# Attention scores: forget-gate bias folded into a 67-row matmul, causal mask moved to the vector reduction, and query/key weights kept in one pair of tiles

A Trainium2 kernel in Tile, reviewed for correctness before it was run.

## The reference

~~~python
import math
import jax, jax.numpy as jnp
from jax import lax
import numpy as np
D_MODEL = 1024
BATCH = 1
SEQ = 1024
DEPTH = 1
FOX_HEAD_DIM = 64
FOX_HEADS = (D_MODEL // 2) // FOX_HEAD_DIM
FOX_WIDTH = FOX_HEADS * FOX_HEAD_DIM
RET_HEAD_DIM = 128
RET_HEADS = (D_MODEL - FOX_WIDTH) // RET_HEAD_DIM
RET_WIDTH = RET_HEADS * RET_HEAD_DIM
MIX_WIDTH = FOX_WIDTH + RET_WIDTH
D_FF = 256 * int(math.ceil(8 * D_MODEL / 3 / 256))
CONV_WIDTH = 3
Q_BLOCK = 128
RET_CHUNK = 128
ROPE_BASE = 10000.0
LN_EPS = 1e-5
GN_EPS = 1e-6
ALPHA = (2 * DEPTH) ** 0.25
BETA = (8 * DEPTH) ** -0.25
IN_SIZES = [FOX_WIDTH, FOX_WIDTH, FOX_WIDTH, FOX_HEADS,
            RET_WIDTH, RET_WIDTH, RET_WIDTH, RET_WIDTH]
IN_COLS = sum(IN_SIZES)
IN_SPLITS = [int(v) for v in np.cumsum(IN_SIZES)[:-1]]
kernel_name = "fox_retnet_hymba_deepnorm_adaln_layer"
def layer_norm(x, g, b):
    xf = x.astype(jnp.float32)
    mu = jnp.mean(xf, axis=-1, keepdims=True)
    var = jnp.mean(jnp.square(xf - mu), axis=-1, keepdims=True)
    y = (xf - mu) * lax.rsqrt(var + LN_EPS)
    return (y * g + b).astype(x.dtype)
def forgetting_attention(q, k, v, log_f):
    B, S, H, Dh = q.shape
    nb = S // Q_BLOCK
    scale = Dh ** -0.5
    cum = jnp.cumsum(log_f.astype(jnp.float32), axis=1).transpose(0, 2, 1)
    kh = k.transpose(0, 2, 1, 3)
    vh = v.transpose(0, 2, 1, 3)
    qb = q.reshape(B, nb, Q_BLOCK, H, Dh).transpose(1, 0, 3, 2, 4)
    cb = cum.reshape(B, H, nb, Q_BLOCK).transpose(2, 0, 1, 3)
    key_pos = jnp.arange(S)
    def block(args):
        qi, ci, start = args
        s = jnp.einsum('bhqd,bhkd->bhqk', qi, kh,
                       preferred_element_type=jnp.float32) * scale
        s = s + ci[..., None] - cum[:, :, None, :]
        q_pos = start + jnp.arange(Q_BLOCK)
        s = jnp.where(key_pos[None, :] <= q_pos[:, None], s, -jnp.inf)
        p = jax.nn.softmax(s, axis=-1)
        return jnp.einsum('bhqk,bhkd->bhqd', p.astype(vh.dtype), vh)
    out = lax.map(block, (qb, cb, jnp.arange(nb) * Q_BLOCK))
    return out.transpose(1, 0, 3, 2, 4).reshape(B, S, H * Dh)
def rotate_half(x):
    x1, x2 = jnp.split(x, 2, axis=-1)
    return jnp.concatenate([-x2, x1], axis=-1)
def retention(q, k, v, g):
    B, S, H, dk = q.shape
    dv = v.shape[-1]
    C = RET_CHUNK
    nc = S // C
    dt = q.dtype
    pos = jnp.arange(S, dtype=jnp.float32)
    inv_freq = ROPE_BASE ** (-jnp.arange(0, dk, 2, dtype=jnp.float32) / dk)
    ang = pos[:, None] * inv_freq[None, :]
    ang = jnp.concatenate([ang, ang], axis=-1)
    cos = jnp.cos(ang)[None, :, None, :].astype(dt)
    sin = jnp.sin(ang)[None, :, None, :].astype(dt)
    q = q * cos + rotate_half(q) * sin
    k = (k * cos + rotate_half(k) * sin) * (dk ** -0.5)
    log_gamma = jnp.log1p(-jnp.exp2(-5.0 - jnp.arange(H, dtype=jnp.float32)))
    idx = jnp.arange(C, dtype=jnp.float32)
    diff = idx[:, None] - idx[None, :]
    inner = jnp.where(diff[None] >= 0,
                      jnp.exp(jnp.maximum(diff, 0.0)[None] * log_gamma[:, None, None]),
                      0.0).astype(dt)
    xi = jnp.exp((idx[None, :] + 1.0) * log_gamma[:, None]).astype(dt)
    zeta = jnp.exp((C - 1.0 - idx[None, :]) * log_gamma[:, None]).astype(dt)
    g_chunk = jnp.exp(C * log_gamma).astype(dt)
    def to_chunks(t):
        return t.reshape(B, nc, C, H, t.shape[-1]).transpose(1, 0, 3, 2, 4)
    qc, kc, vc = to_chunks(q), to_chunks(k), to_chunks(v)
    def step(R, xs):
        qi, ki, vi = xs
        s = jnp.einsum('bhnd,bhmd->bhnm', qi, ki) * inner[None]
        o = (jnp.einsum('bhnm,bhmv->bhnv', s, vi)
             + jnp.einsum('bhnd,bhdv->bhnv', qi, R) * xi[None, :, :, None])
        R = (R * g_chunk[None, :, None, None]
             + jnp.einsum('bhmd,bhmv->bhdv', ki * zeta[None, :, :, None], vi))
        return R, o
    R0 = jnp.zeros((B, H, dk, dv), dt)
    _, o = lax.scan(step, R0, (qc, kc, vc))
    o = o.transpose(1, 0, 3, 2, 4).reshape(B, S, H, dv)
    of = o.astype(jnp.float32)
    mu = jnp.mean(of, axis=-1, keepdims=True)
    var = jnp.mean(jnp.square(of - mu), axis=-1, keepdims=True)
    o = ((of - mu) * lax.rsqrt(var + GN_EPS)).astype(dt).reshape(B, S, H * dv)
    return jax.nn.silu(g) * o
def causal_depthwise_conv(u, w, b):
    S = u.shape[1]
    up = jnp.pad(u, ((0, 0), (CONV_WIDTH - 1, 0), (0, 0)))
    y = b
    for i in range(CONV_WIDTH):
        y = y + up[:, i:i + S, :] * w[i]
    return y
def setup_inputs(seed: int = 0) -> dict:
    key = jax.random.key(seed)
    ks = jax.random.split(key, 16)
    f32 = jnp.float32
    x = jax.random.normal(ks[0], (BATCH, SEQ, D_MODEL), f32)
    c = jax.random.normal(ks[1], (BATCH, D_MODEL), f32)
    w_ada = jax.random.normal(ks[2], (DEPTH, D_MODEL, 6 * D_MODEL), f32) * D_MODEL ** -0.5
    b_ada = 0.01 * jax.random.normal(ks[3], (DEPTH, 6 * D_MODEL), f32)
    col_scale = np.ones((IN_COLS,), np.float32)
    fv0 = 2 * FOX_WIDTH
    col_scale[fv0:fv0 + FOX_WIDTH] = BETA
    rv0 = 3 * FOX_WIDTH + FOX_HEADS + 2 * RET_WIDTH
    col_scale[rv0:rv0 + RET_WIDTH] = BETA
    w_in = (jax.random.normal(ks[4], (DEPTH, D_MODEL, IN_COLS), f32)
            * D_MODEL ** -0.5 * jnp.asarray(col_scale))
    b_f = 2.0 + 0.1 * jax.random.normal(ks[5], (DEPTH, FOX_HEADS), f32)
    w_out = jax.random.normal(ks[6], (DEPTH, MIX_WIDTH, D_MODEL), f32) * MIX_WIDTH ** -0.5 * BETA
    ln1_g = 1.0 + 0.02 * jax.random.normal(ks[7], (DEPTH, D_MODEL), f32)
    ln1_b = 0.02 * jax.random.normal(ks[8], (DEPTH, D_MODEL), f32)
    w_up = jax.random.normal(ks[9], (DEPTH, D_MODEL, 2 * D_FF), f32) * D_MODEL ** -0.5 * BETA
    conv_w = jax.random.normal(ks[10], (DEPTH, CONV_WIDTH, 2 * D_FF), f32) * CONV_WIDTH ** -0.5
    conv_b = 0.02 * jax.random.normal(ks[11], (DEPTH, 2 * D_FF), f32)
    w_down = jax.random.normal(ks[12], (DEPTH, D_FF, D_MODEL), f32) * D_FF ** -0.5 * BETA
    ln2_g = 1.0 + 0.02 * jax.random.normal(ks[13], (DEPTH, D_MODEL), f32)
    ln2_b = 0.02 * jax.random.normal(ks[14], (DEPTH, D_MODEL), f32)
    return {"x": x, "c": c, "w_ada": w_ada, "b_ada": b_ada, "w_in": w_in,
            "b_f": b_f, "w_out": w_out, "ln1_g": ln1_g, "ln1_b": ln1_b,
            "w_up": w_up, "conv_w": conv_w, "conv_b": conv_b, "w_down": w_down,
            "ln2_g": ln2_g, "ln2_b": ln2_b}
def reference(x, c, w_ada, b_ada, w_in, b_f, w_out, ln1_g, ln1_b,
              w_up, conv_w, conv_b, w_down, ln2_g, ln2_b):
    B, S, D = x.shape
    for l in range(DEPTH):
        mod = jax.nn.silu(c) @ w_ada[l] + b_ada[l]
        sh1, sc1, g1, sh2, sc2, g2 = jnp.split(mod[:, None, :], 6, axis=-1)
        h = x * (1.0 + sc1) + sh1
        proj = h @ w_in[l]
        fq, fk, fv, ff, rq, rk, rv, rg = jnp.split(proj, IN_SPLITS, axis=-1)
        log_f = jax.nn.log_sigmoid(ff + b_f[l])
        fox = forgetting_attention(
            fq.reshape(B, S, FOX_HEADS, FOX_HEAD_DIM),
            fk.reshape(B, S, FOX_HEADS, FOX_HEAD_DIM),
            fv.reshape(B, S, FOX_HEADS, FOX_HEAD_DIM), log_f)
        ret = retention(
            rq.reshape(B, S, RET_HEADS, RET_HEAD_DIM),
            rk.reshape(B, S, RET_HEADS, RET_HEAD_DIM),
            rv.reshape(B, S, RET_HEADS, RET_HEAD_DIM), rg)
        mix = jnp.concatenate([fox, ret], axis=-1) @ w_out[l]
        x = layer_norm(ALPHA * x + g1 * mix, ln1_g[l], ln1_b[l])
        h = x * (1.0 + sc2) + sh2
        u = causal_depthwise_conv(h @ w_up[l], conv_w[l], conv_b[l])
        a, bv = jnp.split(u, 2, axis=-1)
        y = (jax.nn.gelu(a, approximate=False) * bv) @ w_down[l]
        x = layer_norm(ALPHA * x + g2 * y, ln2_g[l], ln2_b[l])
    return x
_drawn_inputs = setup_inputs
def setup_inputs(seed=0):
    import zlib
    import numpy as np
    out = dict(_drawn_inputs(seed))
    spreads = {}
    factors = {'b_ada': 8.0,
     'b_f': 64.0,
     'ln1_g': 7.872,
     'ln1_b': 8.283,
     'conv_b': 8.0,
     'ln2_g': 7.517,
     'ln2_b': 7.871}
    for name, (base, spread) in spreads.items():
        noise = np.random.default_rng([zlib.crc32(name.encode()), seed]).standard_normal(out[name].shape)
        drawn = base * np.exp(spread * noise) if base else spread * noise
        out[name] = __import__('jax').numpy.asarray(drawn.astype(out[name].dtype))
    for name, factor in factors.items():
        out[name] = (out[name] * factor).astype(out[name].dtype)
    return out
~~~

## The kernel before

This version passed the check below.

Parts that the change does not touch are left out, as marked.

~~~python
from contextlib import ExitStack
import concourse.bass as bass
import concourse.tile as tile
from concourse import mybir
from concourse.masks import make_identity
from concourse._compat import with_exitstack
F32 = mybir.dt.float32
F32R = mybir.dt.float32r
BF16 = mybir.dt.bfloat16
I32 = mybir.dt.int32
AF = mybir.ActivationFunctionType
ALU = mybir.AluOpType
P = 128
S = 1024
D = 1024
NT = S // P
ND = D // P
FH = 8
RH = 4
DFF = 2816
NFF = DFF // P
ALPHA = 2.0 ** 0.25
LN_EPS = 1e-5
GN_EPS = 1e-6
BIG = 1e30
@with_exitstack
def kernel_body(
    ctx: ExitStack,
    tc: tile.TileContext,
    x: bass.AP,
    xT: bass.AP,
    cT: bass.AP,
    ada1: bass.AP,
    ada2: bass.AP,
    b_cols: bass.AP,
    w_ret: bass.AP,
    w_v: bass.AP,
    b_f: bass.AP,
    w_qk: bass.AP,
    w_out: bass.AP,
    ln1_cols: bass.AP,
    ln_rows: bass.AP,
    w_up: bass.AP,
    conv: bass.AP,
    w_down: bass.AP,
    trig: bass.AP,
    decay: bass.AP,
    rcols: bass.AP,
    out: bass.AP,
):
    nc = tc.nc
    PS = bass.MemoryType.PSUM
    gp = ctx.enter_context(tc.tile_pool(name="gp", bufs=1))
    cp = ctx.enter_context(tc.tile_pool(name="cp", bufs=1))
    sp = ctx.enter_context(tc.tile_pool(name="sp", bufs=1))
    dp = ctx.enter_context(tc.tile_pool(name="dp", bufs=1, space=bass.MemoryType.DRAM))
    NB = {"H": 16, "VM": 10, "R": 4, "X": 16, "S": 3, "T": 4}
    def slot(tag, shape, dtype, name, padded=None):
        return gp.tile(shape, dtype, tag=tag, bufs=NB[tag], name=name, padded_shape=padded)
    def tmp(shape, dtype, name):
        return sp.tile(shape, dtype, tag="T", bufs=4, name=name, padded_shape=[P, 512])
    def small(shape, name):
        return sp.tile(shape, F32, tag="s", bufs=24, name=name)
    def f(ap):
        return ap.bitcast(F32)
    ident = cp.tile([P, P], F32, tag="ident", name="ident")
    make_identity(nc, ident)
    identb = cp.tile([P, P], BF16, tag="identb", name="identb")
    nc.vector.tensor_copy(identb, ident)
    epsc = cp.tile([P, 1], F32, tag="epsc", name="epsc")
    nc.vector.memset(epsc, LN_EPS)
    ones = cp.tile([P, P], F32, tag="ones", name="ones")
    nc.vector.memset(ones, 1.0)
    maskb = cp.tile([P, P], BF16, tag="maskb", name="maskb")
    nc.gpsimd.memset(maskb, 0.0)
    nc.gpsimd.affine_select(
        out=maskb, in_=maskb, pattern=[[-1, P]], compare_op=ALU.is_ge,
        fill=BIG, base=0, channel_multiplier=1,
    )
    tri = cp.tile([P, P], F32, tag="tri", name="tri")
    nc.gpsimd.memset(tri, 1.0)
    nc.gpsimd.affine_select(
        out=tri, in_=tri, pattern=[[1, P]], compare_op=ALU.is_ge,
        fill=0.0, base=0, channel_multiplier=-1,
    )
    cs = cp.tile([P, ND], F32, tag="cs", name="cs")
    nc.sync.dma_start(cs, cT)
    bcol = cp.tile([P, 6, ND], F32, tag="bcol", name="bcol")
    nc.sync.dma_start(bcol, b_cols)
    cse = small([P, ND], "cse")
    nc.scalar.activation(cse, cs, AF.Exp, scale=-1.0)
    nc.vector.tensor_scalar(out=cse, in0=cse, scalar1=1.0, scalar2=None, op0=ALU.add)
    nc.vector.reciprocal(cse, cse)
    nc.vector.tensor_tensor(out=cs, in0=cs, in1=cse, op=ALU.mult)
    mod2 = cp.tile([P, 2, ND], F32, tag="mod2", name="mod2")
    def root_seed(y, t, tensor_scalar):
        tensor_scalar(out=y.bitcast(I32), in0=t.bitcast(I32), scalar1=-0.5,
                      scalar2=float(0x5F3759DF), op0=ALU.mult, op1=ALU.add)
    def root_step(y, t, w, n, tensor_scalar, tensor_tensor):
        if n == 1:
            nc.vector.scalar_tensor_tensor(
                out=w, in0=y, scalar=t, in1=y, op0=ALU.mult, op1=ALU.mult
            )
# ... lines 104 to 113 left out
    ps = ctx.enter_context(tc.tile_pool(name="ps", bufs=1, space=PS))
    def bank2(name):
        return ps.tile([P, 1024], F32, tag="A", bufs=2, name=name)
    def bank(name):
        return ps.tile([P, 512], F32, tag="B", bufs=4, name=name)
    def bcast_rows(src, n):
        return bass.AP(tensor=src.tensor, offset=src.offset, ap=[[0, P], [1, n]])
    order = {}
    def queued(key, fn, *args, **kw):
# ... lines 123 to 127 left out
    gates = dp.tile([2, D], F32, tag="gates", name="gates")
    gcol = cp.tile([P, 2, ND], F32, tag="gcol", name="gcol")
    csb = slot("VM", [P, D], F32, "csb")
    def row_sum(a, sl, out, first, by=None):
        by = csb[:, sl] if by is None else by
        return dict(out=a[:, sl], in0=a[:, sl], in1=by, scale=1.0, scalar=first,
                    op0=ALU.mult, op1=ALU.add, accum_out=out)
    def mod_part(m, j, a):
        out = mod2[:, m, j:j + 1] if m < 2 else gcol[:, m - 2, j:j + 1]
        queued("DVE", nc.vector.tensor_tensor_reduce,
               **row_sum(a, slice(0, D), out, bcol[:, 2 + m, j:j + 1]))
    hhi, hlo = [], []
    def ret_w(h, j, raw):
        tag = "X" if h % 2 == 0 else "VM"
        w = slot(tag, [P, 2, 512], F32R, f"wr{h}_{j}")
        nc.scalar.copy(w[:, 0, :], raw)
        nc.gpsimd.tensor_tensor(out=w[:, 1, :], in0=raw, in1=f(w[:, 0, :]), op=ALU.subtract)
        return w
    def ret_load(h, j, ws):
# ... lines 147 to 149 left out
        ws.append(ret_w(h, j + 1, raw[:, 1, :]))
    def three(pt, ahi, alo, whi, wlo, start, stop, mm=nc.tensor.matmul):
        mm(pt, ahi, whi, start=start, stop=False)
        mm(pt, ahi, wlo, start=False, stop=False)
        mm(pt, alo, whi, start=False, stop=stop)
    def in_turn(*args, **kw):
        queued("PE", nc.tensor.matmul, *args, **kw)
    def vec(fn, **kw):
        return queued("DVE", fn, **kw)
# ... lines 159 to 162 left out
    def turn(*args):
        queued("PE", nc.tensor.transpose, *args)
    blk = tc.block(name='r', schedule_with_timeline_sim=True)
    blk.__enter__()
    csp = [bank2(f"csp{q}")[:, :512] for q in range(2)]
# ... lines 168 to 171 left out
    mod1 = cp.tile([P, ND, 2], F32, tag="mod1", name="mod1")
    hs = {}
    def ret_consts():
        tr = slot("S", [P, 2, NT, 64], F32, "trig")
        queued("SP", nc.sync.dma_start, tr, trig)
        rc = cp.tile([P, 3, RH], F32, tag="rc", name="rc")
# ... lines 178 to 182 left out
        bfb = cp.tile([P, FH], F32, tag="bfb", name="bfb")
        queued("SP", nc.sync.dma_start, bfb, bcast_rows(b_f, FH))
        lnc = cp.tile([P, 2, ND], F32, tag="lnc", name="lnc")
        queued("SP", nc.sync.dma_start, lnc, ln1_cols)
        cw = cp.tile([P, 2 * NFF, 4], F32, tag="cw", name="cw")
        return tr, dec, rc, bfb, lnc, cw
    def h_cuts(j):
        return [slice(0, 512), slice(512, S)] if j == 0 else [slice(0, S)]
    def h_load(j):
        if j >= ND:
# ... lines 193 to 311 left out
    mixR = dp.tile([RH, P, S], F32, tag="mixR", name="mixR")
    def ret_proj(h, c, ws, part, pt):
        if part == 0:
            pt = bank(f"rp{h}_{c}") if (h, c) == (0, NT - 1) else bank2(f"rp{h}_{c}")[:, :512]
# ... lines 316 to 348 left out
    def ret_a(h, c, st):
# ... lines 350 to 356 left out
        if c < NT - 1:
            kz = sp.tile([P, P], F32, tag="kz", bufs=2, name=f"kz{h}_{c}")
            nc.scalar.activation(kz, row[:, P:2 * P], AF.Copy, scale=rc[:, 0, h:h + 1])
            st["kz"] = kz
    def ret_b(h, c, st):
# ... lines 362 to 367 left out
        sT = sp.tile([P, P], F32, tag="sT", bufs=3, name=f"sT{h}_{c}")
        vec(nc.vector.tensor_tensor, out=sT, in0=pS[:, 0:128], in1=dec[:, h, :], op=ALU.mult)
        st["sT", c] = sT
        if c < NT - 1:
            R = sp.tile([P, P], F32, tag="Rs", bufs=3, name=f"R{h}_{c}")
# ... lines 373 to 392 left out
    def ret_swish(h, c, st):
# ... lines 394 to 397 left out
        )
    def ret_norm(h, part, st):
        if part == 0:
            t, r = small([P, NT], f"gt{h}"), small([P, NT], f"gr{h}")
# ... lines 402 to 418 left out
    def ret_gate(h, c, st):
        row = st["st"][c // 2][:, c % 2, :]
        o, g = row[:, 0:P], row[:, 3 * P:4 * P]
        with tc.issue_after(turned["last"].ins):
            nc.scalar.activation(o, o, AF.Identity, scale=st["r"][:, c:c + 1],
                                 bias=st["mr"][:, c:c + 1])
        nc.gpsimd.tensor_tensor(out=o, in0=o, in1=g, op=ALU.mult)
    def ret_out(h, half, st):
        pt = bank(f"py{h}_{half}")
        for i in range(4):
            c = half * 4 + i
            turn(
                pt[:, i * P:(i + 1) * P], st["st"][c // 2][:, c % 2, 0:P], ident
            )
        for q in range(2):
            yt = tmp([P, 256], F32, f"yt{h}_{half}_{q}")
            nc.scalar.copy(yt, pt[:, q * 256:(q + 1) * 256])
            s0 = half * 512 + q * 256
            nc.sync.dma_start(mixR[h, :, s0:s0 + 256], yt)
    wv = []
    def v_load(j):
        for i in range(2):
            raw = slot("R", [P, 520], F32, f"wvr{j + i}")
            nc.sync.dma_start(raw, w_v[:, j + i, :])
            w = slot("X", [P, 2, 520], F32R, f"wv{j + i}", [P, 2, 576])
            nc.scalar.copy(w[:, 0, :], raw)
            eng = nc.vector if j == ND - 2 else nc.gpsimd
            eng.tensor_tensor(
                out=w[:, 1, :], in0=raw, in1=f(w[:, 0, :]), op=ALU.subtract
            )
            wv.append(w)
    sts = []
    def ret_state(h):
        st = [slot("X", [P, 2, 512], F32, f"rst{h}_{i}") for i in range(4)]
        sts.append({
            "st": st,
            "mv": sp.tile([P, NT, 2], F32, tag="mv", bufs=2, name=f"mv{h}"),
# ... lines 456 to 462 left out
    for n in range(RH * NT):
        h, c = divmod(n, NT)
        ta = max(2 * n + A0, 2 * NT - 1 + (5 * n + 3) // 4)
        tb = ta + 1
# ... lines 467 to 480 left out
    RANK = (ret_c, ret_b, ret_a, ret_swish, ret_gate, ret_norm, ret_out)
# ... lines 482 to 484 left out
    def mod_load(n):
        m, j = divmod(n, ND)
        if m < 4:
            mst["next"] = slot("R", [P, D], F32, f"ada2_{m}_{j}")
            nc.sync.dma_start(mst["next"], ada2[m, j])
    def mod_rows(m):
        pt = bank(f"gT{m}")
        turn(pt[:ND, :P], gcol[:, m, :], ident)
        row = tmp([ND, P], F32, f"grow{m}")
        nc.scalar.copy(row, pt[:ND, :P])
        nc.sync.dma_start(gates[m:m + 1, :].rearrange("o (j p) -> (o j) p", p=P), row)
    def mod_piece():
        n = mst.get("n", 0)
        m, j = divmod(n, ND)
        if m < 4:
            a = mst["next"]
# ... lines 501 to 509 left out
    for m in range(NT - 1, RH * NT):
        h, c = divmod(m, NT)
        if c == 0:
            ret_state(h)
            ws, nws = nws, []
        pt = ret_proj(h, c, ws, 0, None)
        emit(2 * m)
        if m < NT:
            ret_spin(3, sts[0])
            ret_spin(4, sts[0])
        ret_proj(h, c, ws, 1, pt)
        ret_rows(h, c, pt, sts[h])
        emit(2 * m + 1)
        if m < NT:
            ret_spin(5, sts[0])
            ret_spin(6, sts[0])
        ret_spin(c, sts[h])
        if m >= NT + 2:
            mod_piece()
        if m > 2 * NT and c == 1:
            mod_piece()
        if m == NT + 1:
            mod_load(0)
        if 0 < h < RH - 1 and 3 <= c < 7:
            ret_load(h + 1, 2 * (c - 3), nws)
        if h == RH - 1 and 2 <= c < 6:
            v_load(2 * (c - 2))
    def fox_w(h):
        raw = slot("R", [P, ND, P], F32, f"wqkr{h}")
        nc.sync.dma_start(raw, w_qk[h])
        whi = slot("X", [P, ND, P], F32R, f"wqh{h}")
        wlo = slot("X", [P, ND, P], F32R, f"wql{h}")
        nc.scalar.copy(whi, raw)
        for q in range(2):
            sl = slice(4 * q, 4 * q + 4)
            nc.vector.tensor_tensor(
                out=wlo[:, sl, :], in0=raw[:, sl, :], in1=f(whi[:, sl, :]), op=ALU.subtract
            )
        return whi, wlo
    L = cp.tile([P, NT, FH], F32, tag="L", name="L")
    V2 = [slot("VM", [P, NT, P], F32R, f"V2_{h}") for h in range(FH)]
    cum_d = dp.tile([64, P], F32, tag="cum_d", name="cum_d")
    def v_proj(c, n):
        n0, n1 = (0, 256) if n == 0 else (256, 520)
        pt = bank2(f"vp{c}_{n}") if c % 2 else bank(f"vp{c}_{n}")
        for j in range(ND):
            three(pt[:, :n1 - n0], hhi[j][:, c * P:(c + 1) * P],
                  hlo[j][:, c * P:(c + 1) * P],
                  wv[j][:, 0, n0:n1], wv[j][:, 1, n0:n1], j == 0, j == ND - 1, in_turn)
        if n == 1:
            nc.vector.tensor_tensor(
                out=L[:, c, :], in0=pt[:, 256:264], in1=bfb, op=ALU.add
            )
        for i in range(4):
            h = 4 * n + i
            a, b = (0, 64) if h % 2 == 0 else (64, 0)
            nc.scalar.copy(V2[h][:, c, a:a + 64], pt[:, i * 64:(i + 1) * 64])
            nc.vector.tensor_tensor(
                out=V2[h][:, c, b:b + 64], in0=pt[:, i * 64:(i + 1) * 64],
                in1=f(V2[h][:, c, a:a + 64]), op=ALU.subtract,
            )
    def lt(name):
        return sp.tile([P, NT, FH], F32, tag="lt", bufs=4, name=name)
    def log_forget():
        e = lt("le")
        nc.scalar.activation(e, L, AF.Abs)
        nc.scalar.activation(e, e, AF.Exp, scale=-1.0)
        z = lt("lz")
        nc.vector.tensor_scalar(out=z, in0=e, scalar1=2.0, scalar2=None, op0=ALU.add)
# ... lines 579 to 591 left out
            out=e, in0=e, scalar=2.0, in1=z, op0=ALU.mult, op1=ALU.mult
        )
        nc.vector.tensor_scalar(out=L, in0=L, scalar1=0.0, scalar2=None, op0=ALU.min)
        nc.vector.tensor_tensor(out=L, in0=L, in1=e, op=ALU.subtract)
        Lp = lt("lp")
        nc.vector.memset(Lp[:, 0, :], 0.0)
        for c in range(1, NT):
            nc.vector.tensor_tensor(
                out=Lp[:, c, :], in0=Lp[:, c - 1, :], in1=L[:, c - 1, :], op=ALU.add
            )
        return Lp
    def cum_forget(Lp):
        pc = bank("pcum")
        in_turn(pc[:, :64], tri, L.rearrange("p c h -> p (c h)"),
                         start=True, stop=False)
        in_turn(pc[:, :64], ones, Lp.rearrange("p c h -> p (c h)"),
                         start=False, stop=True)
        cum = lt("cum")
        cumr = cum.rearrange("p c h -> p (c h)").rearrange("p (h c) -> p h c", h=FH)
        nc.vector.tensor_copy(cumr, pc[:, :64].rearrange("p (c h) -> p h c", h=FH))
        return cum
    def cum_store(cum):
        pc = bank("pcumT")
        turn(pc[:64, :P], cum.rearrange("p c h -> p (c h)"), ident)
        cumT = tmp([64, P], F32, "cumT")
        nc.vector.tensor_copy(cumT, pc[:64, :P])
        nc.sync.dma_start(cum_d, cumT)
    for q in range(2 * NT):
        n, c = 1 - q // NT, q % NT
        v_proj(c, n)
        emit(2 * RH * NT + q)
        if q < 8:
            mod_piece()
        if q in (2, 10):
            mod_rows(q // 8)
        if q == 3:
            w = fox_w(0)
        if q == 8:
            Lp = log_forget()
        if q == 14:
            cum = cum_forget(Lp)
            nw = fox_w(1)
        if q == 15:
            cum_store(cum)
    blk.__exit__(None, None, None)
    mixF = {}
    pins = {}
    def fox_alloc(h):
        t = {n: slot("X", [P, S], F32R, f"{n}{h}") for n in ("qh", "ql", "ks")}
        t["nb"] = slot("X" if h < 2 else "VM", [P, S], F32, f"nb{h}")
        pins["nb"] = nc.sync.dma_start(t["nb"], bass.AP(
            tensor=cum_d.tensor, offset=cum_d.offset + h * S, ap=[[0, P], [1, S]]))
        return t
    def fox_proj(h, w, T, t, part):
        whi, wlo = w
        qh, ql, ks = T["qh"], T["ql"], T["ks"]
        sl = slice(t * 512, (t + 1) * 512)
        if part == 0:
            T["pt"] = bank(f"qk{h}_{t}")
        pt = T["pt"]
        for j in (2 * part, 2 * part + 1):
            nc.tensor.matmul(pt, whi[:, j, :], hhi[j][:, sl], start=(j == 0), stop=False)
            nc.tensor.matmul(pt, whi[:, j, :], hlo[j][:, sl], start=False, stop=False)
            nc.tensor.matmul(
                pt, wlo[:, j, :], hhi[j][:, sl], start=False, stop=(j == ND - 1)
            )
        if part == 3:
            nc.scalar.activation(qh[:64, sl], pt[:64], AF.Copy, scale=-0.125)
            nc.scalar.copy(ks[:64, sl], pt[64:])
            nc.vector.scalar_tensor_tensor(
                out=ql[:64, sl], in0=pt[:64], scalar=-0.125, in1=f(qh[:64, sl]),
                op0=ALU.mult, op1=ALU.subtract,
            )
            nc.vector.tensor_tensor(
                out=ks[64:, sl], in0=pt[64:], in1=f(ks[:64, sl]), op=ALU.subtract
            )
            nc.scalar.copy(qh[64:, sl], f(qh[:64, sl]))
            nc.vector.tensor_copy(ql[64:, sl], f(ql[:64, sl]))
    def fox_scores(h, i, T, beside=None):
        qh, ql, ks, nb = T["qh"], T["ql"], T["ks"], T["nb"]
        span = (i + 1) * P
        tag = "S" if i % 2 == 0 else "R" if h < FH - 1 else "VM"
        Ssb = slot(tag, [P, S], F32, f"S{h}_{i}")
        cuts = [(0, min(max(span, 256), 512))]
        off = 0
        if span > 512:
            cuts.append((512, span))
        if span == 5 * P:
            cuts, off = [(0, 3 * P), (3 * P, 5 * P)], P
        mn = small([P, 1], f"mn{h}_{i}")
        qs = slice(i * P, (i + 1) * P)
        pt = bank2(f"ps{h}_{i}")[:, off:]
        for k0, k1 in cuts:
            last = k0 <= i * P < k1
            nc.tensor.matmul(pt[:, k0:k1], qh[:, qs], ks[:, k0:k1], start=True, stop=False)
            nc.tensor.matmul(pt[:, k0:k1], ql[:, qs], ks[:, k0:k1],
                             start=False, stop=not last)
            if last:
                nc.tensor.matmul(pt[:, i * P:(i + 1) * P], identb, maskb,
                                 start=False, stop=True)
        pins["min"] = nc.vector.tensor_tensor_reduce(
            out=Ssb[:, :span], in0=pt[:, :span], in1=nb[:, :span], scale=1.0, scalar=3e38,
            op0=ALU.add, op1=ALU.min, accum_out=mn,
        )
        if beside is not None:
            beside()
        den = small([P, 1], f"dn{h}_{i}")
        pins["exp"] = nc.scalar.activation(
            Ssb[:, :span], Ssb[:, :span], AF.Exp, scale=-1.0, bias=mn, accum_out=den,
        )
        nc.vector.reciprocal(den, den)
        nc.gpsimd.tensor_tensor(
            out=Ssb[:, :span], in0=Ssb[:, :span], in1=den.to_broadcast([P, span]),
            op=ALU.mult,
        )
        return Ssb
    PT = {}
    SPANS = ((0, 2), (3, 5), (6, 7))
    GROUP = [g for g, (a, b) in enumerate(SPANS) for _ in range(a, b + 1)]
    LAID = (((0, 1, 2),), ((4, 0, 1), (5, 2, 3)), ((0, 1, 2, 3), (4, 5, 6, 7)))
    def where(g, kb, i):
        i0, i1 = SPANS[g]
        for t, part in enumerate(LAID[g]):
            if kb in part:
                at_ = 0
                for o in part[:part.index(kb)]:
                    at_ += (i1 + 1 - min(max(o, i0), i1 - 1)) * P
                return t, at_ + (i - min(max(kb, i0), i1 - 1)) * P
    def blocks(tile_, at_, step, n):
# ... lines 721 to 723 left out
        k = at_ // step
        if lead + P <= step and (k + n) * step <= S:
            return tile_.rearrange("p (k q) -> p k q", q=step)[:, k:k + n, lead:lead + P] \
                if S % step == 0 else \
                tile_[:, k * step:(k + n) * step].rearrange("p (k q) -> p k q", q=step)[:, :, lead:lead + P]
        base = tile_[:, at_:at_ + P]
        return bass.AP(tensor=base.tensor, offset=base.offset, ap=[base.ap[0], [step, n], [1, P]])
    def fox_turn(h, i, Ssb):
        g = GROUP[i]
        a, b = SPANS[g]
        parts = LAID[g]
        if i == a:
            PT[h, g] = [[slot("X", [P, S], F32R, f"pt{h}_{g}_{t}_{u}") for u in range(2)]
                        for t in range(len(parts))]
            t, at_ = where(g, b, b - 1)
            for u in range(2):
                nc.vector.memset(f(PT[h, g][t][u][:, at_:at_ + P]), 0.0)
        for t, part in enumerate(parts):
            kbs = [kb for kb in part if kb <= i]
            n = len(kbs)
            if n == 0:
                continue
            pt = bank(f"pt{h}_{i}_{t}")
            for q, kb in enumerate(kbs):
                nc.tensor.transpose(
                    pt[:, q * P:(q + 1) * P], Ssb[:, kb * P:(kb + 1) * P], ident
                )
            src = pt[:, :n * P].rearrange("p (k q) -> p k q", q=P)
# ... lines 752 to 754 left out
            dh, dl = [blocks(PT[h, g][t][u], at_[0], step, n) for u in range(2)]
            nc.scalar.copy(dh, src)
            nc.vector.tensor_tensor(out=dl, in0=src, in1=f(dh), op=ALU.subtract)
    def fox_pv(h, g):
        odd = h % 2
# ... lines 760 to 762 left out
        for kb in range(i1 + 1):
            q0 = min(max(kb, i0), i1 - 1)
            t, at_ = where(g, kb, q0)
            for u in range(2):
                nc.tensor.matmul(
                    pv[:, (q0 - i0) * P:(i1 + 1 - i0) * P], V2[h][:, kb, :],
                    pts[t][u][:, at_:at_ + (i1 + 1 - q0) * P],
                    start=(kb == 0 and u == 0), stop=(kb == i1 and u == 1),
                    skip_group_check=True,
                )
        a, b = (0, 64) if not odd else (64, 0)
        for j0, j1 in ((i0, min(i1, NT // 2 - 1)), (max(i0, NT // 2), i1)):
            if j0 > j1:
# ... lines 776 to 778 left out
            src = pv[:, (j0 - i0) * P:(j1 + 1 - i0) * P]
            nc.scalar.copy(dst, src[b:b + 64])
            nc.vector.tensor_tensor(out=dst, in0=src[a:a + 64], in1=dst, op=ALU.add)
    AB = cp.tile([P, 2, ND], F32, tag="AB", name="AB")
# ... lines 783 to 787 left out
    x1d = dp.tile([NT, P, D], F32, tag="x1d", name="x1d")
# ... lines 789 to 791 left out
    def cols_hi(key, c, src, sl):
        nc.scalar.copy(hop[key][0][c][:, :, sl], src[:, :, sl])
    def cols_lo(key, c, src, sl):
        hi, lo = hop[key][0][c][:, :, sl], hop[key][1][c][:, :, sl]
        return nc.vector.tensor_tensor(out=lo, in0=src[:, :, sl], in1=f(hi),
                   op=ALU.subtract)
    def op_split_cols(key, c, src, sl):
        cols_hi(key, c, src, sl)
# ... lines 800 to 856 left out
    TOPS = {"t1": (0, 0), "t2": (2, 1), "t3": (0, 1), "t4": (2, 0)}
# ... lines 858 to 870 left out
    wod = [dp.tile([2, P, D], F32, tag=f"wod{m}", name=f"wod{m}") for m in range(ND)]
    PIECES = [(m, slice(n, n + 512)) for m in (4, 5, 6, 7, 0, 1, 2, 3) for n in (0, 512)]
    park, wo = {}, {}
    def park_load(k):
        if k < len(PIECES):
            m, sl = PIECES[k]
            park[k] = [tmp([P, 512], F32, f"park{k}_{u}") for u in range(2)]
            nc.sync.dma_start(park[k][1], w_out[m * P:(m + 1) * P, sl])
    def park_high(k):
        hi, raw = park[k]
        nc.scalar.copy(hi.bitcast(F32R), raw)
    def park_low(k):
        if k in park:
            hi, raw = park[k]
            with tc.issue_after(pins["min"].ins):
                nc.vector.tensor_tensor(out=raw.bitcast(F32R), in0=raw, in1=hi, op=ALU.subtract)
    def park_store(k):
        if k in park:
# ... lines 889 to 898 left out
    def x_load(i):
        acc = slot("VM", [P, D], F32, f"acc{i}")
        nc.sync.dma_start(acc, x[i * P:(i + 1) * P, :])
        accs.append(acc)
    def op_load(i):
        if i < 2:
            so = tmp([P, 512], F32, f"mr{i}")
        else:
            so = sos[i] = slot("S", [P, S], F32, f"so{i}")
# ... lines 908 to 912 left out
    def op_split(i, m4):
        half, q0 = i // 4, (i % 4) * P
        s_ = slot("R", [P, 2, 4, P], F32R, f"mxs{i}_{m4}")
        for k in range(2):
            if m4 == 0:
                src = mixF[k, half][:, :, q0:q0 + P]
            else:
                src = rows_[i][:, 256 * k:256 * k + 256].rearrange("p (h s) -> p h s", h=2)
            nc.scalar.copy(s_[:, 0, 2 * k:2 * k + 2, :], src)
            nc.vector.tensor_tensor(
                out=s_[:, 1, 2 * k:2 * k + 2, :], in0=src,
                in1=f(s_[:, 0, 2 * k:2 * k + 2, :]), op=ALU.subtract,
            )
        mxs[i, m4] = s_
    def op_half(i, m4, n, mid=None):
# ... lines 928 to 933 left out
        s_ = mxs[i, m4]
        sl = slice(n * 512, (n + 1) * 512)
        for m in range(4 * m4, 4 * m4 + 4):
            if mid is not None and m == 4 * m4 + 2:
                mid()
            three(ops[i][n], s_[:, 0, m % 4, :], s_[:, 1, m % 4, :],
# ... lines 940 to 944 left out
    def op_sum(i, n):
        acc, t_ = accs[i], sos[i][:, 512:1024]
        if n == 0:
            osum[i] = small([P, 2], f"osum{i}")
        sl = slice(n * 512, (n + 1) * 512)
        nc.vector.tensor_tensor(out=t_, in0=ops[i][n], in1=g_row[:, sl], op=ALU.mult)
        pins["sum"] = nc.vector.scalar_tensor_tensor(out=acc[:, sl], in0=acc[:, sl], scalar=ALPHA, in1=t_,
            op0=ALU.mult, op1=ALU.add, accum_out=osum[i][:, n:n + 1])
    def op_mean(i):
# ... lines 954 to 958 left out
        nc.scalar.activation(sos[i], accs[i], AF.Square, bias=nmu, accum_out=r)
        nc.scalar.activation(r, r, AF.Sqrt, scale=1.0 / D, bias=epsc)
    def op_norm(i):
        acc, r, nmu = accs[i], osum[i, "r"], osum[i, "nmu"]
        nc.vector.reciprocal(r, r)
        pins["bias"] = nc.vector.tensor_tensor(out=nmu, in0=nmu, in1=r, op=ALU.mult)
        pins["norm"] = nc.scalar.activation(acc, acc, AF.Identity, scale=r, bias=nmu)
        nc.sync.dma_start(x1d[i], acc)
    def op_end(i):
        for n in range(2):
            op_sum(i, n)
        op_mean(i)
        op_norm(i)
    NK = NFF // 2
    sd = dp.tile([4, NK, P, 512], F32, tag="sd", name="sd")
    td = dp.tile([4, NK, P, 512], F32, tag="td", name="td")
    wdq = w_down.rearrange("(k t p) d -> t k p d", t=2, p=P)
    def add_to(dst, src):
        return nc.gpsimd.dma_start(dst, src, accum_op=ALU.add, max_dma_last_dim=2048)
    def down_base(m):
        for q, k in [divmod(v, NK) for v in range(m, 4 * NK, FH)]:
            t, n = ((0, 0), (1, 1), (1, 1), (1, 0))[q]
            with tc.issue_after(pins["nb"].ins):
                nc.sync.dma_start(td[q, k], wdq[t, k][:, n * 512:(n + 1) * 512])
    LAG = 3
    LOWS = [NT * h + i for h in range(FH - 1) for i in ((0, 3, 5) if h in (3, 5) else (3, 5))]
    LOWS = {v: k for k, v in enumerate(LOWS)}
    LOADS = {0: (4, 5), 1: (6, 7), 2: (0, 1), 3: (2, 3)}
    T = {0: fox_alloc(0)}
    for part in range(4):
        fox_proj(0, w, T[0], 0, part)
    fox_proj(0, w, T[0], 1, 0)
    Sb = {}
    def proj(h, i):
        if i < 3:
            fox_proj(h, w, T[h], 1, i + 1)
        elif h + 1 < FH:
            fox_proj(h + 1, w, T[h + 1], *divmod(i - 3, 4))
    for s_ in range(FH * NT + LAG + 1):
        h, i = divmod(s_, NT)
        if h < FH:
            if i == 0:
                if h % 4 == 0:
                    for half in range(2):
                        mixF[h // 4, half] = slot("VM", [P, 2, 512], F32, f"mixF{h // 4}_{half}")
            if i == 3:
                w = nw
                if h + 1 < FH:
                    T[h + 1] = fox_alloc(h + 1)
            if i >= 3:
                proj(h, i)
            k = LOWS.get(s_)
            Sb[s_] = fox_scores(h, i, T[h], None if k is None else lambda: park_low(k))
            if i == 4 and h + 2 < FH:
                nw = fox_w(h + 2)
            if i == 6:
                down_base(h)
            if k is not None:
                park_store(k)
            for v, k in LOWS.items():
                if s_ == max(v - 4, 0):
                    park_load(k)
                if s_ == v - 2:
                    with tc.issue_after(pins["exp"].ins):
                        park_high(k)
        r = s_ - LAG - 1
        if r >= 0 and r % NT in (2, 5, 7):
            fox_pv(r // NT, GROUP[r % NT])
        r = s_ - LAG
        if 0 <= r < FH * NT:
            fox_turn(r // NT, r % NT, Sb.pop(r))
        if h < FH and not (i >= 3):
            proj(h, i)
        if h == FH - 1 and i == 0:
            for q in range(2):
                op_load(q)
            g_row = slot("S", [P, D], F32, "g_row0")
            nc.sync.dma_start(g_row, bcast_rows(gates[0], D))
        if h == FH - 1:
            for m in LOADS.get(i, ()):
                wo_load(m)
            if i in (2, 3):
                op_split(i - 2, 1)
            if i >= NT - 2:
                op_half(0, 1, i - NT + 2)
        if s_ == FH * NT:
            for q in range(2):
                x_load(q)
                sos[q] = slot("X", [P, S], F32, f"so{q}")
        if s_ == FH * NT + 1:
            op_mm(1, 1)
            op_split(0, 0)
    cwv = cw[:, NFF:, :].rearrange("p (k t) c -> p k t c", t=2)
    for sel in (cwv[:, :, 0, 0:3], cwv[:, :, 1, 3:4]):
        nc.vector.tensor_scalar(out=sel, in0=sel, scalar1=-1.0, scalar2=None, op0=ALU.mult)
    gd = dp.tile([NFF, P, S], F32, tag="gd", name="gd")
    ra, rb, rs, W = {}, {}, {}, {}
    def w_load(ff, u):
# ... lines 1057 to 1060 left out
    def w_hi(raw, tag, name):
        hi = slot(tag, [P, ND, P], F32R, f"{name}h")
        lo = slot(tag, [P, ND, P], F32R, f"{name}l")
        nc.scalar.copy(hi, raw)
        return raw, hi, lo
    def w_lo(raw, hi, lo):
        nc.vector.tensor_tensor(out=lo, in0=raw, in1=f(hi), op=ALU.subtract)
        return [(hi[:, k:k + 4, :], lo[:, k:k + 4, :]) for k in (0, 4)]
    def w_split(raw, tag, name):
# ... lines 1070 to 1090 left out
    def w_4(ff, tag="S"):
        if ff < NFF:
# ... lines 1093 to 1095 left out
            w = slot(tag, [P, 2, 4, P], F32R, f"wZ{ff}")
            nc.scalar.copy(w[:, 0], a[:, 4:8, :])
            nc.vector.tensor_tensor(out=w[:, 1], in0=a[:, 4:8, :], in1=f(w[:, 0]),
                op=ALU.subtract)
            W[ff, 3] = (w[:, 0], w[:, 1])
    OPB = {1: "11", 2: "21", 3: "22", 4: "t4", 5: "t1", 6: "t2", 7: "t3"}
    def prod(ff, p, pt, start, stop, sl=slice(0, 512)):
        whi, wlo = W[ff, p]
        b = hop[OPB[p]]
        for j in range(4):
            bh, bl = b[0][j // 2][:, j % 2, sl], b[1][j // 2][:, j % 2, sl]
            three_w(pt, whi[:, j, :], wlo[:, j, :], bh, bl, start and j == 0, stop and j == 3)
    def three_w(pt, whi, wlo, bh, bl, start, stop):
        nc.tensor.matmul(pt, whi, bh, start=start, stop=False, skip_group_check=True)
        nc.tensor.matmul(pt, whi, bl, start=False, stop=False, skip_group_check=True)
        nc.tensor.matmul(pt, wlo, bh, start=False, stop=stop, skip_group_check=True)
    def rows(u, n):
        return u.rearrange("p (q t s) -> p t q s", t=2, s=P)[:, n]
# ... lines 1114 to 1116 left out
    def snap(pt, name):
        t = tmp([P, 512], F32, name)
        pins["snap"] = nc.scalar.copy(t, pt)
        return t
    def up_banks(ff):
        ups[ff] = {"X": bank(f"uX{ff}"), "YZ": bank2(f"uY{ff}")}
    def up_y(ff):
        st = ups[ff]
        st["a"] = slot("VM", [P, S], F32, f"ua{ff}")
        nc.vector.tensor_tensor(out=rows(st["a"], 0), in0=four(st["YZ"][:, 0:512]),
            in1=four(st["s1"]), op=ALU.add)
    def up_12(ff):
# ... lines 1129 to 1131 left out
        st = ups[ff]
        prod(ff, 1, st["X"], True, False)
        st["s1"] = snap(st["X"], f"u1_{ff}")
        prod(ff, 2, st["YZ"][:, 0:512], True, True)
        up_y(ff)
    def up_65(ff, n):
        st, sl = ups[ff], slice(256 * n, 256 * n + 256)
        prod(ff, 6, st["X"][:, sl], False, False, sl)
        prod(ff, 5, st["YZ"][:, 512:1024][:, sl], n == 0, False, sl)
    def up_657(ff):
        st = ups[ff]
        x_, z = st["X"], st["YZ"][:, 512:1024]
        sl = slice(256 if ff == 0 else 0, 512)
        prod(ff, 6, x_[:, sl], False, False, sl)
        st["U2"] = snap(x_, f"u2_{ff}")
# ... lines 1147 to 1257 left out
    LATE = [(4, k) for k in range(NK - 3, NK)]
# ... lines 1259 to 1314 left out
    def gated(i, n, src, dst):
# ... lines 1316 to 1320 left out
        else:
            nc.vector.tensor_tensor(out=dst, in0=src, in1=g_, op=ALU.mult)
    def part(i, n, src):
        sl = slice(n * 512, (n + 1) * 512)
        gated(i, n, src, src)
# ... lines 1326 to 1378 left out
    PORD = (1, 2, 6, 5, 3, 7, 4)
    prep = [(p, k) for p in PORD for k in range(NK)]
    AHEAD = 11
# ... lines 1382 to 1400 left out
    SIDE = {
# ... lines 1402 to 1414 left out
    X_ = [bank(f"dX{i}") for i in range(4)]
    for pi, p in enumerate(PORD[:-1]):
        on_x = p in (1, 6, 7)
        if p in (2, 5):
            Z_ = banks4(f"dZ{p}_")
# ... lines 1420 to 1485 left out
def kernel(**inputs):
# ... lines 1487 to 1521 left out
    for name, v in arrs.items():
        v = np.ascontiguousarray(v)
        arrays[f"in_{name}_dram"] = v
        args.append(nc.dram_tensor(f"in_{name}_dram", v.shape, mybir.dt.from_np(v.dtype), kind="ExternalInput").ap())
    args.append(nc.dram_tensor("out_0_dram", (S, D), F32, kind="ExternalOutput").ap())
# ... lines 1527 to 1531 left out
~~~

## The change

The change removes the identity-times-mask matmul and the per-head broadcast of the cumulative forget gate. Each score block becomes two float32r matmuls: high and low query against high key, then high query with three rows of ones against low key with the cumulative gate split in three float32r parts. One shared `late` tile supplies the causal mask inside the DVE min-reduction. The split query/key weights live in a single pair of tiles that is refilled by halves between projections, which frees slots and spreads the splitting work.

~~~diff
--- before.py
+++ after.py
@@ -64,20 +64,12 @@
     def f(ap):
         return ap.bitcast(F32)
     ident = cp.tile([P, P], F32, tag="ident", name="ident")
     make_identity(nc, ident)
-    identb = cp.tile([P, P], BF16, tag="identb", name="identb")
-    nc.vector.tensor_copy(identb, ident)
     epsc = cp.tile([P, 1], F32, tag="epsc", name="epsc")
     nc.vector.memset(epsc, LN_EPS)
     ones = cp.tile([P, P], F32, tag="ones", name="ones")
     nc.vector.memset(ones, 1.0)
-    maskb = cp.tile([P, P], BF16, tag="maskb", name="maskb")
-    nc.gpsimd.memset(maskb, 0.0)
-    nc.gpsimd.affine_select(
-        out=maskb, in_=maskb, pattern=[[-1, P]], compare_op=ALU.is_ge,
-        fill=BIG, base=0, channel_multiplier=1,
-    )
     tri = cp.tile([P, P], F32, tag="tri", name="tri")
     nc.gpsimd.memset(tri, 1.0)
     nc.gpsimd.affine_select(
         out=tri, in_=tri, pattern=[[1, P]], compare_op=ALU.is_ge,
@@ -533,23 +525,22 @@
         if 0 < h < RH - 1 and 3 <= c < 7:
             ret_load(h + 1, 2 * (c - 3), nws)
         if h == RH - 1 and 2 <= c < 6:
             v_load(2 * (c - 2))
-    def fox_w(h):
-        raw = slot("R", [P, ND, P], F32, f"wqkr{h}")
-        nc.sync.dma_start(raw, w_qk[h])
-        whi = slot("X", [P, ND, P], F32R, f"wqh{h}")
-        wlo = slot("X", [P, ND, P], F32R, f"wql{h}")
-        nc.scalar.copy(whi, raw)
-        for q in range(2):
-            sl = slice(4 * q, 4 * q + 4)
-            nc.vector.tensor_tensor(
-                out=wlo[:, sl, :], in0=raw[:, sl, :], in1=f(whi[:, sl, :]), op=ALU.subtract
-            )
-        return whi, wlo
+    wraw = {}
+    def fox_load(h):
+        wraw[h] = slot("R", [P, ND, P], F32, f"wqkr{h}")
+        nc.sync.dma_start(wraw[h], w_qk[h])
+    def fox_w(h, half):
+        sl = slice(4 * half, 4 * half + 4)
+        raw, (whi, wlo) = wraw[h], wqk
+        nc.scalar.copy(whi[:, sl, :], raw[:, sl, :])
+        nc.vector.tensor_tensor(
+            out=wlo[:, sl, :], in0=raw[:, sl, :], in1=f(whi[:, sl, :]), op=ALU.subtract
+        )
     L = cp.tile([P, NT, FH], F32, tag="L", name="L")
     V2 = [slot("VM", [P, NT, P], F32R, f"V2_{h}") for h in range(FH)]
-    cum_d = dp.tile([64, P], F32, tag="cum_d", name="cum_d")
+    cum_d = dp.tile([3, 64, P], F32, tag="cum_d", name="cum_d")
     def v_proj(c, n):
         n0, n1 = (0, 256) if n == 0 else (256, 520)
         pt = bank2(f"vp{c}_{n}") if c % 2 else bank(f"vp{c}_{n}")
         for j in range(ND):
@@ -612,11 +603,17 @@
         return cum
     def cum_store(cum):
         pc = bank("pcumT")
         turn(pc[:64, :P], cum.rearrange("p c h -> p (c h)"), ident)
-        cumT = tmp([64, P], F32, "cumT")
-        nc.vector.tensor_copy(cumT, pc[:64, :P])
-        nc.sync.dma_start(cum_d, cumT)
+        parts = tmp([64, 3 * P], F32R, "cumT").rearrange("h (u q) -> h u q", u=3)
+        rest = tmp([64, P], F32, "cumr")
+        nc.vector.tensor_copy(parts[:, 0, :], pc[:64, :P])
+        nc.vector.tensor_tensor(out=rest, in0=pc[:64, :P], in1=f(parts[:, 0, :]),
+                                op=ALU.subtract)
+        nc.vector.tensor_copy(parts[:, 1, :], rest)
+        nc.vector.tensor_tensor(out=parts[:, 2, :], in0=rest, in1=f(parts[:, 1, :]),
+                                op=ALU.subtract)
+        nc.sync.dma_start(cum_d.rearrange("u h q -> h u q"), f(parts))
     for q in range(2 * NT):
         n, c = 1 - q // NT, q % NT
         v_proj(c, n)
         emit(2 * RH * NT + q)
@@ -624,28 +621,42 @@
             mod_piece()
         if q in (2, 10):
             mod_rows(q // 8)
         if q == 3:
-            w = fox_w(0)
+            wqk = [slot("X", [P, ND, P], F32R, f"wq{n}") for n in "hl"]
+            fox_load(0)
+            for half in range(2):
+                fox_w(0, half)
         if q == 8:
             Lp = log_forget()
+        if q == 12:
+            cum = cum_forget(Lp)
+        if q == 13:
+            cum_store(cum)
         if q == 14:
-            cum = cum_forget(Lp)
-            nw = fox_w(1)
-        if q == 15:
-            cum_store(cum)
+            fox_load(1)
     blk.__exit__(None, None, None)
     mixF = {}
     pins = {}
+    late = slot("X", [P, S], F32, "late")
+    nc.gpsimd.memset(late, 0.0)
+    nc.gpsimd.affine_select(
+        out=late[:, S - P:], in_=late[:, S - P:], pattern=[[-1, P]], compare_op=ALU.is_ge,
+        fill=BIG, base=0, channel_multiplier=1,
+    )
+    q1s = [slot("X", [P, S], F32R, f"q1_{p}") for p in range(2)]
+    NC = 64 + 3
+    for q1 in q1s:
+        nc.gpsimd.memset(f(q1[64:NC, :]), 1.0)
     def fox_alloc(h):
-        t = {n: slot("X", [P, S], F32R, f"{n}{h}") for n in ("qh", "ql", "ks")}
-        t["nb"] = slot("X" if h < 2 else "VM", [P, S], F32, f"nb{h}")
-        pins["nb"] = nc.sync.dma_start(t["nb"], bass.AP(
-            tensor=cum_d.tensor, offset=cum_d.offset + h * S, ap=[[0, P], [1, S]]))
+        t = {"qq": slot("X", [P, S], F32R, f"qq{h}"), "kk": slot("X", [P, S], F32R, f"kk{h}"),
+             "kc": slot("X" if h < 2 else "VM", [P, S], F32R, f"kc{h}"), "q1": q1s[h % 2]}
+        pins["nb"] = nc.gpsimd.dma_start(
+            t["kc"][64:NC, :].rearrange("u (c q) -> u c q", q=P), cum_d[:, h * NT:h * NT + NT, :])
         return t
-    def fox_proj(h, w, T, t, part):
-        whi, wlo = w
-        qh, ql, ks = T["qh"], T["ql"], T["ks"]
+    def fox_proj(h, T, t, part):
+        whi, wlo = wqk
+        qq, q1, kk, kc = T["qq"], T["q1"], T["kk"], T["kc"]
         sl = slice(t * 512, (t + 1) * 512)
         if part == 0:
             T["pt"] = bank(f"qk{h}_{t}")
         pt = T["pt"]
@@ -655,21 +666,21 @@
             nc.tensor.matmul(
                 pt, wlo[:, j, :], hhi[j][:, sl], start=False, stop=(j == ND - 1)
             )
         if part == 3:
-            nc.scalar.activation(qh[:64, sl], pt[:64], AF.Copy, scale=-0.125)
-            nc.scalar.copy(ks[:64, sl], pt[64:])
+            nc.scalar.activation(qq[:64, sl], pt[:64], AF.Copy, scale=-0.125)
+            nc.scalar.copy(kk[:64, sl], pt[64:])
             nc.vector.scalar_tensor_tensor(
-                out=ql[:64, sl], in0=pt[:64], scalar=-0.125, in1=f(qh[:64, sl]),
+                out=qq[64:, sl], in0=pt[:64], scalar=-0.125, in1=f(qq[:64, sl]),
                 op0=ALU.mult, op1=ALU.subtract,
             )
             nc.vector.tensor_tensor(
-                out=ks[64:, sl], in0=pt[64:], in1=f(ks[:64, sl]), op=ALU.subtract
+                out=kc[:64, sl], in0=pt[64:], in1=f(kk[:64, sl]), op=ALU.subtract
             )
-            nc.scalar.copy(qh[64:, sl], f(qh[:64, sl]))
-            nc.vector.tensor_copy(ql[64:, sl], f(ql[:64, sl]))
+            nc.scalar.copy(q1[:64, sl], f(qq[:64, sl]))
+            nc.vector.tensor_copy(kk[64:, sl], f(kk[:64, sl]))
     def fox_scores(h, i, T, beside=None):
-        qh, ql, ks, nb = T["qh"], T["ql"], T["ks"], T["nb"]
+        qq, q1, kk, kc = T["qq"], T["q1"], T["kk"], T["kc"]
         span = (i + 1) * P
         tag = "S" if i % 2 == 0 else "R" if h < FH - 1 else "VM"
         Ssb = slot(tag, [P, S], F32, f"S{h}_{i}")
         cuts = [(0, min(max(span, 256), 512))]
@@ -681,17 +692,12 @@
         mn = small([P, 1], f"mn{h}_{i}")
         qs = slice(i * P, (i + 1) * P)
         pt = bank2(f"ps{h}_{i}")[:, off:]
         for k0, k1 in cuts:
-            last = k0 <= i * P < k1
-            nc.tensor.matmul(pt[:, k0:k1], qh[:, qs], ks[:, k0:k1], start=True, stop=False)
-            nc.tensor.matmul(pt[:, k0:k1], ql[:, qs], ks[:, k0:k1],
-                             start=False, stop=not last)
-            if last:
-                nc.tensor.matmul(pt[:, i * P:(i + 1) * P], identb, maskb,
-                                 start=False, stop=True)
+            nc.tensor.matmul(pt[:, k0:k1], qq[:, qs], kk[:, k0:k1], start=True, stop=False)
+            nc.tensor.matmul(pt[:, k0:k1], q1[:NC, qs], kc[:NC, k0:k1], start=False, stop=True)
         pins["min"] = nc.vector.tensor_tensor_reduce(
-            out=Ssb[:, :span], in0=pt[:, :span], in1=nb[:, :span], scale=1.0, scalar=3e38,
+            out=Ssb[:, :span], in0=pt[:, :span], in1=late[:, S - span:], scale=1.0, scalar=3e38,
             op0=ALU.add, op1=ALU.min, accum_out=mn,
         )
         if beside is not None:
             beside()
@@ -985,33 +991,32 @@
     LOWS = {v: k for k, v in enumerate(LOWS)}
     LOADS = {0: (4, 5), 1: (6, 7), 2: (0, 1), 3: (2, 3)}
     T = {0: fox_alloc(0)}
     for part in range(4):
-        fox_proj(0, w, T[0], 0, part)
-    fox_proj(0, w, T[0], 1, 0)
+        fox_proj(0, T[0], 0, part)
+    fox_proj(0, T[0], 1, 0)
     Sb = {}
     def proj(h, i):
         if i < 3:
-            fox_proj(h, w, T[h], 1, i + 1)
+            fox_proj(h, T[h], 1, i + 1)
         elif h + 1 < FH:
-            fox_proj(h + 1, w, T[h + 1], *divmod(i - 3, 4))
+            fox_proj(h + 1, T[h + 1], *divmod(i - 3, 4))
     for s_ in range(FH * NT + LAG + 1):
         h, i = divmod(s_, NT)
         if h < FH:
             if i == 0:
                 if h % 4 == 0:
                     for half in range(2):
                         mixF[h // 4, half] = slot("VM", [P, 2, 512], F32, f"mixF{h // 4}_{half}")
             if i == 3:
-                w = nw
                 if h + 1 < FH:
                     T[h + 1] = fox_alloc(h + 1)
             if i >= 3:
                 proj(h, i)
             k = LOWS.get(s_)
             Sb[s_] = fox_scores(h, i, T[h], None if k is None else lambda: park_low(k))
             if i == 4 and h + 2 < FH:
-                nw = fox_w(h + 2)
+                fox_load(h + 2)
             if i == 6:
                 down_base(h)
             if k is not None:
                 park_store(k)
@@ -1028,8 +1033,10 @@
         if 0 <= r < FH * NT:
             fox_turn(r // NT, r % NT, Sb.pop(r))
         if h < FH and not (i >= 3):
             proj(h, i)
+        if i in (1, 3) and h + 1 < FH:
+            fox_w(h + 1, i // 2)
         if h == FH - 1 and i == 0:
             for q in range(2):
                 op_load(q)
             g_row = slot("S", [P, D], F32, "g_row0")
~~~

## The check

The check is the build for the chip, then a run in the instruction-level simulator with its race detector on. The run must end, and the outputs must be finite and agree with the reference within bounds. The ways it can end:

A. it passes
B. a data race: two accesses to the same memory (SBUF, PSUM or DRAM) that nothing orders, a PSUM bank conflict among them
C. a semaphore race: a wait that different increments can meet, or an increment or clear that is not ordered with a wait and can change what the wait sees
D. deadlock or hang: instructions wait on each other for ever, whether the build finds the cycle, the simulator stops, or the run times out
E. NaN or inf turns up in an output or on the way
F. wrong values: finite, but they differ from the reference by more than the check allows
G. a read of memory that was never written or still holds another tile's data, or an access out of bounds
H. the build refuses the kernel: no space, an operand or instruction that the hardware rules do not allow, or a check of the builder such as low-precision accumulation
I. the chip stops the program with an error

## The review, before the run

**Algebra.** `qq=[qh;ql]` against `kk=[kh;kh]` gives qh·kh + ql·kh. `q1=[qh;1,1,1]` against `kc=[kl;c0,c1,c2]` gives qh·kl + cum. Only ql·kl is lost, the term that `three` drops everywhere else. The sign agrees with `scale=-0.125` and `AF.Exp, scale=-1.0, bias=mn`.

**Mask.** `late[:, S - P:]` keeps 0 where p − q ≥ 0 and holds 1e30 elsewhere. `late[:, S - span:]` puts that block on the last 128 of `span` columns, the diagonal block for every `i`. The sum stays finite and its exponential is 0.

**Unwritten rows.** Rows 67–127 of `q1` and `kc` are never written. Both operands are cut at `:NC`, so no NaN enters. Rows 64–66 of `q1` are set once, and later heads write only `q1[:64, sl]`.

**Single weight pair.** Head h's second half reads j=0,1 before i=0, j=2,3 at i=0, j=4,5 at i=1 and j=6,7 at i=2.
- `fox_w(h + 1, 0)` overwrites j=0–3 at the end of i=1, and its first reader is at i=3.
- `fox_w(h + 1, 1)` overwrites j=4–7 at the end of i=3, and its first reader is at i=5.
- Every old read precedes the overwrite in program order, so Tile orders each pair.
- `wraw[1]` is loaded at q=14. `wraw[h+2]` is loaded at i=4 and used in the next head.

**`q1` reuse.** Head h+2 first writes `q1s[h % 2]` at i=6 of head h+1, after the last scores of head h.

**X slots (16).** The persistent tiles are `wqk` 2, `late` 1 and `q1s` 2. Two heads of `qq`, `kk`, `kc` add at most 6, giving 11. `PT` adds at most 4, because each group's `fox_pv` precedes the next group's first write. The peak is 15.

**R slots (4).** One `wraw` is now held for seven steps. Two odd-step score tiles are live beside it, giving 3.

**VM slots (10).** `kc2` is first written at step 11, while eight `V2` and two `mixF` tiles hold all ten. It waits for `fox_pv(0, 2)`, which comes later in that step. The DMA now sits on the Pool queue. The Pool work that this `fox_pv` needs, the scaling of `S0_7`, is at step 7, so there is no cycle. The old `nb` tile had the same lifetime.

**Cumulative gate.** L is complete after q=7, `log_forget` is at q=8, and the store is at q=13. The layout `cum_d[u, h*NT+c, q]` matches the transposed (h c) rows. Source and destination are both [3, 8, 128]. Three rounded parts carry the fp32 value, and `b_f` near 128 makes these sums practically zero. The store and the later load share a Tile DRAM tile, which orders them.

**float32r load.** The F32 to F32R transfer counts as a cast. The Trainium skill's page "DMA: Bandwidth & Descriptors" allows that only from GpSimd, and `nc.gpsimd.dma_start` is used. The `memset` through `f(...)` follows the existing one on `PT`.

**`pins["nb"]`.** It is now a Pool instruction, so `issue_after` in `down_base` adds no edge to the SP DMAs. That loses a scheduling hint only; `td` is still tracked as a tile.

**Engine rules.** Each DVE instruction has at most one PSUM input. Partition moves between 0 and 64 are in the old code too. In the 5·P case the cuts still split at the bank boundary. Each cut has one start and one stop. `identb` and `maskb` have no other use in the shown code.

**Least trusted place.** `q1[:NC, qs], kc[:NC, k0:k1]` is a float32r matmul over 67 partitions, fed by a casting DMA and a float32 memset of ones. It is the only point where a builder rule could refuse; no stated rule forbids it.

Chances: A 84%, B 2%, C 1%, D 4%, E 1%, F 2%, G 1%, H 4%, I 1%.

Forecast: A

## The result

The version passed the check. It also gave the right result on a Trainium2 chip.

## Why

No earlier failing try and no run with a part left out is shown. The pass says that the whole met the check on these inputs. Which line matters most is read from the code.

**One weight pair for all heads.** Head h's second half is projected in four parts: j=0,1 at i=7 of the head before (for head 0, before the loop), then j=2,3, j=4,5 and j=6,7 at i=0, 1 and 2. `if i in (1, 3) and h + 1 < FH: fox_w(h + 1, i // 2)` overwrites j=0–3 after the i=1 projection and j=4–7 at i=3. Each overwrite stands in code after the last old read. The new halves are first read at i=3 and i=5. Tile turns that code order into waits. Refilling the second half at i=1 would have put new j=6,7 under head h's last part. Tile would have ordered that faithfully, and the numbers would have been wrong with no race (not run).

**Partly written tiles.** Rows 67–127 of `q1` and `kc` are never written. Both operands of `q1[:NC, qs], kc[:NC, k0:k1]` stop at row 67. Dropping `:NC` on both would have read rows that these tiles never wrote, which the simulator refuses, whether nothing was ever written there or they still belong to an earlier tile of the slot (not run). The rows of ones survive because `q1s` is held for all heads and, of `q1`, `fox_proj` writes only `q1[:64, sl]`. A fresh `q1` per head without its own memset would have left rows 64–66 unwritten.

**Mask.** `late` is zero except for its last 128 columns, which hold 1e30 where the key lies after the query. `late[:, S - span:]` ends on those columns for every span, so they meet the diagonal block. With `late[:, :span]`, only the full span of 1024 would have been masked (not run).

**Accumulation.** Each cut has one `start=True` and one `stop=True` matmul over the same columns. At span 640 the offset of 128 puts the cuts at bank columns 128–512 and 512–768, so each stays in one bank.

**Slots.** After the block, tag X needs 2 weight tiles, 1 `late`, 2 `q1`, up to 6 for two heads and up to 4 `PT` tiles: 15 of 16. For VM, `kc2` is a tight case (`kc3` at step 19 waits in the same way for `fox_pv(1, 2)`). In code order the Pool load of `kc2` (step 11) comes first and `fox_pv(0, 2)`, whose reads free `V2[0]`, comes later in the same step. The load waits for those reads. They need the transposes and copies of steps 9 and 10 and Pool scaling up to step 7, all earlier in code, so no cycle closes in the printed lines.

**The gate load.** The transfer from an F32 DRAM tile into F32R counts as a cast. The Trainium skill's page "DMA: Bandwidth & Descriptors" allows a cast only from GpSimd, and `nc.gpsimd.dma_start` is used. Left on `nc.sync`, as the old `nb` load was, it would have broken that rule.

**What is not settled.** `b_f` is drawn near 2 and multiplied by 64, so the gate's input is about 128. The forget logs are then practically zero, and so is `cum`. The outputs therefore hardly test the sign of the gate rows, their head order or the three-way split. Those rest on reading: `cum_d[:, h * NT:h * NT + NT, :]` matches the (h c) rows that `cum_store` writes. That the loss of ql·kl stays within the bounds is shown for these inputs and no others. The left-out lines, `wo_load` among them, were not counted.

## On a chip

This version also gave the right result on a Trainium2 chip, so for these inputs the question a simulator pass leaves open, whether the silicon agrees, is answered. One run does not cover every timing. The Trainium skill's page "PSUM — Partial Sum Buffer" says that a group whose `has_written` bits another group clears gives wrong numbers with no error, and here each score cut lies in its own bank with one `start=True` matmul, so the other cut's start does not clear its bits.

## The review in hindsight

The forecast was right. Two steps decided it. The part-by-part account of "Single weight pair" put every old read before its overwrite. The VM count placed `fox_pv(0, 2)` after the waiting Pool DMA and then asked whether that `fox_pv` needs any Pool work behind the DMA; it does not. Cutting both operands at `:NC` closed the NaN suspicion, and the casting rule closed the DMA question.

One conclusion could have been drawn further. The review says "`b_f` near 128 makes these sums practically zero" and uses this only to calm the numerics. The same fact means that the check barely tests the new gate path: a wrong sign or head order there would probably pass as well. That is a limit on what a pass shows, and it does not change the letter.

## What to carry to other kernels

When per-trip tiles become one tile refilled in parts, list which trip last reads each part and which trip refills it: ordered accesses can still deliver the wrong contents. When a matmul operand is only partly written, check that both operands are cut to the written rows and that constant rows outlive every rewrite of the tile. When a load moves to another queue and may wait for a slot, check that the work freeing the slot needs nothing queued behind that load. Ask too whether the test inputs make the changed term large enough to be tested.
